# A change to a kernel

A Trainium2 kernel in raw Bass. Each change is traced through the code before it is run; then its result is given, and at the end why.

## The inputs

From the reference program:

~~~python
D_MODEL = 2048
BATCH = 1
SEQ = 128
DEPTH = 1
DEC_BATCH = 1
DEC_SEQ = 512
PAST_LEN = 128
GRID_W = 64
N_MOD = 6
EPS = 1e-6
GLA_HEADS = 4
GLA_DK = D_MODEL // 16
GLA_DV = D_MODEL // 8
GLA_KW = GLA_HEADS * GLA_DK
GLA_VW = GLA_HEADS * GLA_DV
GLA_RANK = 16
GLA_TAU = 16.0
GLA_CHUNK = 64
SWA_HEADS = 16
SWA_KV_HEADS = 4
SWA_GROUP = SWA_HEADS // SWA_KV_HEADS
SWA_HEAD_DIM = 64
SWA_QW = SWA_HEADS * SWA_HEAD_DIM
SWA_KVW = SWA_KV_HEADS * SWA_HEAD_DIM
WINDOW = 128
SWA_BLOCK = 128
ROPE_BASE = 10000.0
N_EXPERTS = 16
EXPERT_FF = D_MODEL // 2
CAPACITY_FACTOR = 2
IN_WIDTHS = (GLA_KW, GLA_KW, GLA_VW, GLA_VW, GLA_RANK, GLA_RANK, SWA_QW, SWA_KVW, SWA_KVW, D_MODEL, D_MODEL)
IN_DIM = 2 * GLA_KW + 2 * GLA_VW + 2 * GLA_RANK + SWA_QW + 2 * SWA_KVW + 2 * D_MODEL
kernel_name = 'hybrid_gla_swa_ec_diffusion_step'
~~~

The reference program's inputs, by name, type and shape:

~~~text
x_prompt: float32 [1, 128, 2048]
x_sample: float32 [1, 512, 2048]
state_gla_fwd: float32 [1, 1, 4, 128, 256]
state_gla_bwd: float32 [1, 1, 4, 128, 256]
cache_k: float32 [1, 1, 128, 4, 64]
cache_v: float32 [1, 1, 128, 4, 64]
c: float32 [1, 2048]
c_ctx: float32 [2048]
w_mod: float32 [1, 2048, 12288]
b_mod: float32 [1, 12288]
g_norm1: float32 [1, 2048]
w_in: float32 [1, 2048, 8736]
w_dec_f: float32 [1, 16, 512]
b_dec_f: float32 [1, 512]
w_dec_b: float32 [1, 16, 512]
b_dec_b: float32 [1, 512]
g_gla: float32 [1, 1024]
attn_sink: float32 [1, 16]
w_branch_a: float32 [1, 1024, 2048]
w_branch_b: float32 [1, 1024, 2048]
w_out: float32 [1, 2048, 2048]
g_norm2: float32 [1, 2048]
w_router: float32 [1, 2048, 16]
w_exp_gate: float32 [1, 16, 2048, 1024]
w_exp_up: float32 [1, 16, 2048, 1024]
w_exp_down: float32 [1, 16, 1024, 2048]
g_final: float32 [2048]
~~~

## The kernel

This version passes the check below. Parts that the changes do not touch are left out, as marked.

~~~python
from contextlib import ExitStack
import numpy as np
import concourse.bass as bass
from concourse import mybir
F32 = mybir.dt.float32
F32R = mybir.dt.float32r
I32 = mybir.dt.int32
U32 = mybir.dt.uint32
ALU = mybir.AluOpType
ACT = mybir.ActivationFunctionType
AX = mybir.AxisListType
ds = bass.ds
P = 128
D = 2048
KT = D // P
LAT, CTX = 512, 128
TOK = LAT + CTX
NT = TOK // P
EPS = 1e-6
BANK = 512
GH, GK, GV, RANK = 4, 128, 256, 16
# ... lines 22 to 27 left out
NE, FF = 16, 1024
FT = FF // P
CAP_L = 2 * LAT // NE
CAP_C = 2 * CTX // NE
CAP = CAP_L + CAP_C
COL_GV = 2 * GH * GK
COL_GR = COL_GV + GH * GV
COL_GA = COL_GR + GH * GV
COL_SQ = COL_GA + 2 * RANK
COL_SKV = COL_SQ + SH * HD
COL_GATE_A = COL_SKV + 2 * SKV * HD
COL_GATE_B = COL_GATE_A + D
GA_TILES = 3
SLOTS = 4
SLOT = 2048
# ... lines 43 to 59 left out
    return 2 * m + 1
EXP_G = 3 * 8
X1_BANKS = (5, 6, 7, 2, 3, 4)
# ... lines 63 to 69 stand in the diff
GRANULES_BY = (2, 4, 4, 4)
DVE_SQUARES = (2, 4)
SP = 4
AHEAD = 3
P_A = 0
P_GATE = P_A + 9 * KT
P_OUT = P_GATE + 4 * 48
MOD_ROWS = [[r for r in range(48) if 3 + 24 * (r // 24) + r % 24 * 21 // 24 == k] for k in range(48)]
GATE_PIECES = ((0, KT), (KT, 8), (KT + 8, KT), (2 * KT + 8, 8))
P_EXP = P_OUT + 4 * KT
# ... lines 80 to 92 left out
    before = np.where(i[None, :] >= i[:, None], 0.0, -1e30)
    after = np.where(i[None, :] <= i[:, None], 0.0, -1e30)
# ... lines 95 to 108 left out
U_PLACE = [(5, 0, 3, 0), (6, 0, 4, 0), (5, 1, 3, 0), (6, 1, 4, 0), (5, 0, 7, 3), (6, 0, 8, 4), (5, 1, 7, 3),
# ... lines 110 to 113 left out
        self.eng, self.sem, self.base, self.n = eng, sem, 0, 0
    def step(self, ins):
        ins.then_inc(self.sem, 1)
        self.n += 1
        self.eng.wait_ge(self.sem, self.base + self.n)
# ... lines 119 to 126 left out
def build(nc, T):
# ... lines 128 to 132 left out
    w_eg = T["w_exp_gate"][0].rearrange("e (g p k) n -> e g p k n", p=P, k=2)
    w_eu = T["w_exp_up"][0].rearrange("e (g p k) n -> e g p k n", p=P, k=2)
    w_ed = T["w_exp_down"][0].rearrange("e (k p) n -> e p k n", p=P)
# ... lines 136 to 145 left out
    with ExitStack() as ctx:
        def sb(name, shape, dt=F32):
            return ctx.enter_context(nc.sbuf_tensor(name, shape, dt))
        def sem(name):
            return ctx.enter_context(nc.semaphore(name))
        ps = ctx.enter_context(nc.psum_tensor("ps", [P, 8, BANK], F32))
        cst = sb("cst", [P, C_END])
        ring = sb("ring", [P, SLOTS, SLOT])
        hT = sb("hT", [P, KT, TOK])
        ar_at = nc.sbuf_base
        ar = sb("ar", [P, 30288])
        modc = sb("modc", [P, BANK])
        cond32 = sb("cond32", [P, KT, 32])
        stat = sb("stat", [P, 2 * NT])
        decay = sb("decay", [P, 4, NCH])
        rs_gla = sb("rs_gla", [P, NT * GH])
        sink = sb("sink", [P, SH])
# ... lines 163 to 169 stand in the diff
        part = decay
        fixT = soft[:, 0, 0:2, :].rearrange("p a b -> p (a b)").rearrange("p (b c) -> p b c", c=2)
        ident = cst[:, C_ID:C_ID + P]
        def area(at, *dims):
            n = int(np.prod(dims))
            v = ar[:, at:at + n]
            if len(dims) == 2:
                v = v.rearrange("p (a b) -> p a b", a=dims[0])
            if len(dims) == 3:
                v = v.rearrange("p (a b c) -> p a b c", a=dims[0], b=dims[1])
            return v
        def split_area(name, at, *dims):
            return nc.alloc_sbuf_tensor_at(name, [P, *dims], F32R, offset=ar_at + 4 * at)
        def hT_area(at, n):
            return hT[:, :, :].rearrange("p k t -> p (k t)")[:, at:at + n]
        modrow = area(29264, 2, BANK)
        junk, junk2 = area(8 * D, D), area(10752, D)
# ... lines 187 to 241 left out
        gt2 = area(28240, D)
# ... lines 243 to 249 left out
        tkT = area(27488, 2, ROWS)
        tkD = area(27584, 2, 16)
        tkI = area(27616, 16)
        aff_sums = area(27632, NT, 16)
        flip = cst[0:CAP_L, C_FLIP:C_FLIP + CAP_L]
# ... lines 255 to 279 stand in the diff
        mr_a, mr_d, s_mT, mb_ld, rows_ld, h_m = (
            sem("mod_rows_by_act"), sem("mod_rows_by_dve"),
            sem("mod_rows_transposed_then_summed"), sem("mod_bias"), sem("rows_loaded"), sem("h_modulated"))
# ... lines 283 to 310 left out
        n2_sq, n2_h, n2_tr, n2_cp, n2_st, lg_pe = (sem("x1_squares_summed_then_rooted"), sem("xs_normed"), sem("x1_transposed"),
                                                   sem("x1T_copied"), sem("x1_scaled_stored"), sem("logits_by_chunk"))
        af_e, af_r, af_tr, af_cp, tk_d, tk_tr, tk_cp = (sem("aff_exp"), sem("aff_rows"), sem("aff_transposed"),
                                                        sem("aff_copied"), sem("topk"), sem("topk_transposed"), sem("topk_ready"))
        gi_cp, xs_ld, xs_tr = sem("gather_index"), sem("xs_then_last_rows_gathered"), sem("xs_transposed")
        hd_s, hd_r, hd_tr, hd_cp, ye_r, ye_st = (
            sem("gate_silu"), sem("hidden_then_last_rows_summed"), sem("hidden_transposed"), sem("hidden_copied_then_last_squares_summed"),
            sem("expert_out"), sem("expert_added"))
        y_ld, y_sq, y_r = [sem(f"states_then_y_loaded{t}") for t in range(NT)], sem("y_rooted"), sem("y_ready")
# ... lines 320 to 324 left out
        def gate_split(sp, n, q, lo, hi):
            first = GATE_PIECES[q][0]
            def mod_sums(k):
                dve = sp.eng
                for r in MOD_ROWS[first + k]:
                    m, kk = r // 4, r % 4
# ... lines 331 to 390 left out
        def copy_pT(act, u):
            for i, _ in enumerate(unit_keys(units[u][0])[1]):
# ... lines 393 to 396 left out
                act.activation(pT_of(u, i), ps[:, turned_bank(n), :], ACT.Copy).then_inc(pt_cp, 1)
        def copy_o(act, u):
            t, g = units[u]
            act.wait_ge(pv_pe, u + 1)
            act.activation(swT[:, 2 * g:2 * g + 2, t * P:(t + 1) * P],
# ... lines 402 to 410 stand in the diff
            else:
                eng.wait_ge(piece_used, last + (SP + 1))
        class Split:
            def __init__(self, eng, high):
                self.eng, self.high = eng, high
            def pieces(self, first, turn, granule, gturn, src, lo, hi, beside=None):
                for k in range(lo, hi):
                    s, g = (first + k) % SP, granule(k) if callable(granule) else granule + k // 4
                    raw = ring[:, g % SLOTS, :].rearrange("p (k n) -> p k n", k=4)[:, k % 4, :]
                    if self.high:
                        if k % 4 == 0:
                            self.eng.wait_ge(slot_ready[g % SLOTS], gturn * 16 + 16 * (g // SLOTS + 1))
                        self.eng.wait_ge(piece_used, turn + (first + k + 1))
                        self.eng.activation(spW[:, s, 0, :], raw, ACT.Copy)
                        self.eng.activation(spX[:, s, 0, :], (src[k] if type(src) is dict else src[:, k, :]), ACT.Copy).then_inc(piece_high, 1)
                    else:
                        self.eng.wait_ge(piece_high, turn + (first + k + 1))
# ... lines 428 to 475 left out
        def _(sync):
            def load(g, src, dst=None):
                first, turn = g
# ... lines 479 to 485 left out
            def k2(v):
                return v.rearrange("p (k n) -> p k n", k=2)
            for t in range(NT):
                sync.dma_start(xrow[:, t, :], x_of[t]).then_inc(x_ld[t], 16)
            for m in (1, 0):
                for q in range(SECTIONS):
                    for j in range(4):
                        cols = slice(m * D + q * BANK, m * D + (q + 1) * BANK)
# ... lines 494 to 504 left out
            loaded = {"W": 0, "M": 0}
            for at, (kind, i) in enumerate(CHUNK_ORDER):
                block, j = loaded[kind] // 4, loaded[kind] % 4
                loaded[kind] += 1
                col = (0, BANK, 2 * BANK, 3 * BANK, COL_GR, COL_GR + BANK, COL_SKV, COL_SQ, COL_SQ + BANK)[i]
# ... lines 510 to 513 left out
            with sync.Fori(0, 4) as n:
                for j in range(12):
                    w, at = (w_a, w_b)[j // 6], j % 6
                    if at < 4:
                        src = w_in[:, 4 * at:4 * at + 4, ds(n * BANK + (COL_GATE_A, COL_GATE_B)[j // 6], BANK)]
                    else:
                        src = w[:, 4 * (at - 4):4 * (at - 4) + 4, ds(n * BANK, BANK)]
                    load((G_GATE + gate_place(j), n * 24), src, k4)
                    cols = ds(n * BANK + 5 * D, BANK) if j >= 8 else ds(n * (2 * BANK) + (3 * D + j // 4 * BANK), BANK)
                    load((G_GATE + mod_place(j), n * 24), w_mod[:, 4 * (j % 4):4 * (j % 4) + 4, cols], k4)
# ... lines 524 to 538 stand in the diff
            sync.wait_ge(piece_used, SP + P_EXP)
            for j in range(2, 5):
                expert(0, j)
# ... lines 542 to 555 stand in the diff
            sync.wait_ge(y_sto, 16 * (NT + 2))
        @block.gpsimd
        def _(pool):
            pool.dma_start(cst[:, 0:P], T["consts"][:, 0:P]).then_inc(rows_ld, 16)
            for at, src in ((0, T["c"][0]), (KT, T["c_ctx"]), (2 * KT, T["b_mod"][0, 0:2 * D]), (4 * KT, T["g_norm1"][0])):
                rows = src.rearrange("(k p) -> k p", p=P)
                pool.dma_start(cond[at:at + rows.shape[0], :], rows).then_inc(rows_ld, 16)
            def mod_load(dst, who, part, s, n=P):
                pool.dma_start(dst, row_bcast(mod_dram[who, part * D:(part + 1) * D], n)).then_inc(s, 16)
# ... lines 565 to 567 left out
            for who in range(2):
                pool.dma_start(mod_dram[who:who + 1, 2 * D:6 * D], T["b_mod"][0:1, 2 * D:6 * D]).then_inc(mb_ld, 16)
# ... lines 570 to 585 left out
            def load_state(s):
                h, dr = s // 2, s % 2
                src = T["state_gla_bwd" if dr else "state_gla_fwd"][0, 0, h]
# ... lines 589 to 641 left out
            for half in range(4):
                cols = slice(half * BANK, (half + 1) * BANK)
# ... lines 644 to 664 left out
            def store_x1(n):
                pool.wait_ge(wo_ev, NT * (n + 1))
                cols = slice(n * BANK, (n + 1) * BANK)
                pool.dma_start(y_dram.rearrange("(t p) d -> p t d", p=P)[:, :, cols], x1[:, :, cols]).then_inc(x1_st, 16)
            def store_scaled(n):
                pool.wait_ge(x1_sc, NT * (n + 1))
                cols = slice(n * BANK, (n + 1) * BANK)
# ... lines 672 to 720 left out
            with pool.Fori(0, NE - 2) as e:
# ... lines 722 to 727 left out
                pool.tensor_copy(sidx[:, :], idxT[0:CAP, ds(e, 1)]).then_inc(pool_step, 1)
# ... lines 729 to 735 left out
            pool.wait_ge(xs_tr, NE)
# ... lines 737 to 740 left out
            pool.wait_ge(pool_step, NE)
            gather(idxT[0:CAP, NE:NE + 1])
# ... lines 743 to 749 stand in the diff
                pool.dma_start(y_of[t], yrow[t]).then_inc(y_sto, 16)
            pool.wait_ge(y_sto, 16 * NT)
            pool.wait_ge(y_r, NT + 1)
            pool.indirect_dma_start(x_out[0], bass.IndirectOffsetOnAxis(ap=sidx[0:CAP_L, :], axis=0), last_rows[0:CAP_L, :], None)\
                .then_inc(y_sto, 16)
            pool.wait_ge(y_r, NT + 2)
            pool.indirect_dma_start(x_out[1], bass.IndirectOffsetOnAxis(ap=gidx[0:CAP_C, :], axis=0), last_prompt[0:CAP_C, :],
                                    None).then_inc(y_sto, 16)
        @block.tensor
        def _(pe):
            def slot(first, turn):
                s = first % SLOTS
                pe.wait_ge(slot_ready[s], turn * 16 + 16 * (first // SLOTS + 1))
                return ring[:, s, :]
            pe.sem_inc(slot_used, SLOTS)
            pe.sem_inc(piece_used, SP)
# ... lines 766 to 1066 left out
            for u, (t, g) in enumerate(units):
                _, blocks = unit_keys(t)
                first = first_block[u]
# ... lines 1070 to 1111 left out
            def mod_sum(n, part, bank_copied=None):
# ... lines 1113 to 1116 left out
                for i in range(4):
                    cols = slice(i % 2 * 2 * P, (i % 2 + 1) * 2 * P)
# ... lines 1119 to 1163 left out
            def x1_transposes(c, t):
                i = NT * c + t
                pe.wait_ge(x1_sc, i + 1)
                bank = X1_BANKS[i % 6]
# ... lines 1168 to 1217 left out
            def turned_rows(i, v):
                pe.transpose(ps[0:CAP_L, 7, i * ROWS:(i + 1) * ROWS], v[0:ROWS, 0:CAP_L], ident[0:ROWS, 0:ROWS]).then_inc(tk_tr, 1)
            def prompt_rows(i, v):
                return pe.matmul(ps[CAP_L:CAP, 7, i * ROWS:(i + 1) * ROWS], v[0:ROWS, 0:CAP_C], ident[0:ROWS, 0:ROWS],
                                 start=True, stop=True)
            pe.wait_ge(tk_d, 1)
            turned_rows(0, vals)
            prompt_rows(0, vals)
            pe.wait_ge(tk_d, 2)
            turned_rows(1, idxf)
            pe.wait_ge(tk_d, 3)
            pe.matmul(ps[0:CAP_L, 6, 0:2 * NE], flip, tkT[0:CAP_L, :, NE:2 * NE], start=True, stop=True).then_inc(tk_tr, 1)
# ... lines 1230 to 1302 stand in the diff
            def x_copies(t):
                for q in range(4):
                    act.wait_ge(h_tr, 4 * t + q + 1)
                    act.activation(hT[:, 4 * q:4 * q + 4, t * P:(t + 1) * P],
                                   ps[:, q, :].rearrange("p (k t) -> p k t", k=4), ACT.Copy).then_inc(h_cp, 1)
# ... lines 1308 to 1315 left out
            def mod_rows(section):
                act.wait_ge(slot_used, SLOTS + 4 * section + 4)
                act.activation(modrow[:, 0, :], ps[:, 7, :], ACT.Copy).then_inc(mr_a, 1)
# ... lines 1319 to 1583 left out
            def copy_x1T(c):
                for t in range(NT):
                    i = NT * c + t
                    act.wait_ge(n2_tr, i + 2)
                    act.activation(x1T[c][:, :, t * P:(t + 1) * P],
                                   ps[:, X1_BANKS[i % 6], :].rearrange("p (k t) -> p k t", k=4), ACT.Copy).then_inc(n2_cp, 1)
# ... lines 1590 to 1592 left out
            act.wait_ge(lg_pe, 1)
            act.activation(x1T[3][:, :, TOK:TOK + 2], kept[:, :, :], ACT.Copy)
            copy_x1T(3)
            act.wait_ge(n2_sq, 1)
            act.activation(stat[:, NT:2 * NT], stat[:, 0:NT], ACT.Sqrt, scale=1.0 / D, bias=epsb[:, :]).then_inc(n2_sq, 1)
            act.wait_ge(lg_pe, 4)
            act.activation(lgT[:, LAT:TOK + 2], ps[:, 1, 0:CTX + 2], ACT.Copy).then_inc(lg_cp, 1)
            act.wait_ge(lg_pe, 5)
            act.activation(lgT[:, 0:LAT], ps[:, 0, :], ACT.Copy).then_inc(lg_cp, 1)
            act.wait_ge(af_e, 1)
# ... lines 1603 to 1673 stand in the diff
        def _(dve):
            ch = Chain(dve, dve_step)
# ... lines 1676 to 1684 left out
            dve.sem_inc(mT_free, 1)
            dve.sem_inc(ye_free, 1)
            dve.sem_inc(ye_r, 1)
# ... lines 1688 to 1819 left out
            def state_chain(s, lo, hi):
# ... lines 1821 to 1824 left out
                for u in range(lo, hi):
                    c = order[u]
                    bank, half, made, _ = U_PLACE[u]
# ... lines 1828 to 1837 left out
                    src, dst = (8, 9) if u == 1 else (u - 2, u - 1)
# ... lines 1839 to 1842 left out
            def out_copies(h):
                for i, b in enumerate((2, 1, 0)):
# ... lines 1845 to 1847 left out
                    src = ps[:, b, 0:n * GV].rearrange("p (t v) -> p t v", t=n)
# ... lines 1849 to 1983 left out
            def scale_x1(n, b):
                cols, who = slice(n * BANK, (n + 1) * BANK), b // 4
# ... lines 1986 to 2055 left out
            dve.tensor_copy(tkT[0:CAP_L], ps[0:CAP_L, 7, 0:2 * ROWS].rearrange("p (v c) -> p v c", v=2)).then_inc(tk_d, 1)
            dve.wait_ge(tk_d, 3)
            dve.wait_ge(tk_tr, 3)
            first, turned = tkT[0:CAP_L, :, 0:NE], ps[0:CAP_L, 6, 0:2 * NE].rearrange("p (v c) -> p v c", v=2)
            ch.step(dve.tensor_tensor(tkD[0:CAP_L], first, turned, ALU.subtract))
            ch.step(dve.scalar_tensor_tensor(tkI[0:CAP_L, :], tkD[0:CAP_L, 0, :], 0.0, tkD[0:CAP_L, 1, :], ALU.is_ge, ALU.mult))
            ch.step(dve.tensor_tensor(tkI[0:CAP_L, :], tkI[0:CAP_L, :], turned[:, 1, :], ALU.add))
            dve.tensor_copy(gidx[0:CAP_L, :], tkI[0:CAP_L, 0:1])
            dve.wait_ge(tk_tr, 4)
            dve.tensor_copy(gidx[CAP_L:CAP, :], ps[CAP_L:CAP, 7, 5 * NE:5 * NE + 1]).then_inc(gi_cp, 1)
            ch.step(dve.tensor_copy(tkT[CAP_L:CAP], ps[CAP_L:CAP, 7, 0:2 * ROWS].rearrange("p (v c) -> p v c", v=2)))
            dve.tensor_copy(idxT[0:CAP_L, 0:NE], tkI[0:CAP_L, 0:NE])
            dve.tensor_copy(idxT[CAP_L:CAP, 0:NE], tkT[CAP_L:CAP, 1, 2 * NE:]).then_inc(tk_cp, 1)
            ch.step(dve.tensor_scalar(tkP[0:CAP_C, :], ps[0:CAP_C, 7, 2 * ROWS + ROWS - 1:3 * ROWS], -float(LAT), None, ALU.add))
# ... lines 2070 to 2097 stand in the diff
                to = ye[0:CAP, :].rearrange("r (k m) -> r k m", k=2)[:, :, lo // 2:hi // 2]
# ... lines 2099 to 2114 stand in the diff
                r = stat[:, NT + t:NT + t + 1]
# ... lines 2116 to 2193 stand in the diff
INS = ["x_prompt", "x_sample", "state_gla_fwd", "state_gla_bwd", "cache_k", "cache_v", "c", "c_ctx", "w_mod", "b_mod",
       "g_norm1", "w_in", "w_dec_f", "b_dec_f", "w_dec_b", "b_dec_b", "g_gla", "attn_sink", "w_branch_a",
       "w_branch_b", "w_out", "g_norm2", "w_router", "w_exp_gate", "w_exp_up", "w_exp_down", "g_final"]
OUTS = [("y_prompt", (1, CTX, D)), ("y_sample", (1, LAT, D)), ("ns_fwd", (1, 1, GH, GK, GV)),
        ("ns_bwd", (1, 1, GH, GK, GV)), ("nk", (1, 1, CTX, SKV, HD)), ("nv", (1, 1, CTX, SKV, HD))]
def kernel(**inputs):
# ... lines 2200 to 2204 left out
    T = {name: nc.dram_tensor(name, a.shape, F32, kind="ExternalInput").ap() for name, a in arrays.items()}
    for name, shape in OUTS:
        T[name] = nc.dram_tensor(name, shape, F32, kind="ExternalOutput").ap()
# ... lines 2208 to 2210 left out
~~~

## The check

Each version is built for the chip and then run in the instruction-level simulator with its race detector on. The run must end, and the outputs must be finite and agree with the reference within bounds. A version can fail by a data race, a semaphore race, a deadlock, NaN or inf, wrong values, a read of memory that it has not written, or a refusal by the build. The simulator fills memory that was never written with NaN and refuses most reads of bytes that still belong to an earlier tile. The race detector takes semaphore waits and drains, with what follows from them, as order. Queue order serves between TensorE's matmuls and transposes, except in the row-tile case below; on another engine it does not order a compute instruction's write after an earlier compute instruction's read, whatever the distance. It also counts as data races, when nothing orders them, two engines on one PSUM bank and 32-partition quadrant, reads included; two matmuls from different row tiles of one tiling mode into one bank and quadrant; and two Pool instructions in which different Q7 cores both read or both write the same 16 partitions, the cores being counted from each operand's start partition. A wait on an engine's compute instruction covers its earlier compute instructions. Most reads of SBUF or PSUM bytes last written under another tensor's name are refused, padding included.

## Change 1, to the kernel above

~~~diff
--- before.py
+++ after.py
@@ -63,7 +63,7 @@
 XW = D + 16
 PLACE = (0, 3, 1, 4, 2)
 ROWS = 3 * 16
-ESLOTS = 8
+ESLOTS = 16
 TA, TB = 3 * P, TOK - 3 * P
 SECTIONS = 4
 X_TRANSPOSE = {0: (0, 1), 1: (2,), 2: (3,)}
@@ -163,7 +163,7 @@
         soft = sb("soft", [P, 2, 5, GRP])
         aff = sb("aff", [P, 1, NT + 1, 16])
         idxT = sb("idxT", [P, NE + 2], U32)
-        gateT = sb("gateT", [P, NE])
+        gateT = sb("gateT", [P, 2, NE])
         epsb = sb("epsb", [P, 1])
         gidx = sb("gidx", [CAP, 1], U32)
         sidx = sb("sidx", [CAP, 1], U32)
@@ -255,25 +255,27 @@
         vals, idxf = area(26496, CAP), area(26576, CAP)
         idxu = area(26656, CAP).bitcast(U32)
         xs = area(0, XW)
-        xsT = split_area("split_xsT", XW, 2, KT, CAP)
-        hidT = split_area("split_hidT", XW + 2560, 2, FT, CAP)
-        hid = area(XW + 3840, FF)
-        ye = area(XW + 4864, D)
-        spE = split_area("split_experts", XW + 6912, SP, 2, SLOT)
-        exp_slot = [ring[:, 0, :], ring[:, 1, :]] + [hT_area(i * SLOT, SLOT) for i in range(5)] + [area(XW + 6912 + SP * 2 * SLOT, SLOT)]
+        xsT = area(XW, KT, CAP)
+        hidT = area(XW + 1280, 4, 2 * CAP_L)
+        hidT_c = area(XW + 1792, 4, 48)
+        hid, hid_c = area(XW + 1984, BANK), area(XW + 1984 + BANK, BANK)
+        ye = area(XW + 3008, D)
+        ar_slot = [area(XW + 5056 + i * SLOT, SLOT) for i in range(9)]
+        exp_slot = [ring[:, 0, :], ring[:, 1, :]] + [hT_area(i * SLOT, SLOT) for i in range(5)] + ar_slot[4:] + ar_slot[:4]
         gfin = ring[:, 2, :]
         yrow = [area(0, D), arows, exp_slot[0], exp_slot[1], exp_slot[2]]
         y_part = ring[0:CAP, 3, :]
-        last_rows, last_prompt = area(XW, D), area(XW + 6912, D)
+        last_rows, last_prompt = exp_slot[3], exp_slot[4]
         tkP = area(27712, 1)
         s_cst = sem("consts_loaded")
         slot_ready = [sem(f"slot_ready{s}") for s in range(SLOTS)]
         slot_used = sem("slots_used")
-        exp_ready = [sem(f"expert_slot_ready{s}") for s in range(ESLOTS)]
+        exp_ready = [sem(f"expert_slots_ready{s}") for s in range(ESLOTS // 2)]
         piece_high, piece_ready, piece_used = sem("pieces_high"), sem("pieces_ready"), sem("pieces_used")
-        xs_first, up_half = sem("xs_first_transposed"), sem("up_half_product_then_last_banks")
-        mT_st, mT_free, mT_ld, xs_h, xs_l, hd_h = (sem("merged_stored"), sem("merged_free"), sem("merged_loaded"),
-                                                   sem("xs_high"), sem("xs_low"), sem("hidden_high_then_last_rows_squared"))
+        exp_used = sem("expert_weights_used")
+        xs_first, up_half = sem("xs_first_transposed"), sem("gate_then_prompt_products_then_last_banks")
+        mT_st, mT_free, mT_ld, xs_cp, hd_h = (sem("merged_stored"), sem("merged_free"), sem("merged_loaded"),
+                                              sem("xs_copied"), sem("last_rows_squared"))
         s_condT, s_condS, s_cond0, s_bg, s_eps = (sem("cond_transposed"), sem("cond_silu"), sem("cond_cleared"),
                                                   sem("cond_bias_copied"), sem("eps_set_then_squares_by_dve"))
         s_mT_rd, first_high = sem("mod_rows_read"), sem("first_weights_high")
@@ -402,9 +404,19 @@
                            ps[:, 6, 0:2 * P].rearrange("p (c q) -> p c q", c=2), ACT.Copy).then_inc(pv_cp, 1)
         def parts(*places):
             return [(k, ps[:, b, at * CAP:(at + n) * CAP].rearrange("p (k t) -> p k t", k=n)) for k, b, at, n in places]
-        xs_parts = parts((0, 0, 0, 6), (6, 1, 0, 6), (12, 2, 0, 4))
+        xs_parts = parts((0, 7, 0, 6), (6, 0, 0, 6), (12, 1, 0, 4))
         first_xs_parts = parts((0, 4, 0, 6), (6, 5, 0, 6), (12, 6, 0, 4))
-        hid_parts = parts((0, 2, 0, 4), (4, 3, 0, 4))
+        hid_parts = [(hidT[:, 0:2, :], ps[:, 3, 0:2 * P].rearrange("p (q r) -> p q r", q=2)),
+                     (hidT[:, 2:4, :], ps[:, 1, 0:2 * P].rearrange("p (q r) -> p q r", q=2)),
+                     (hidT_c, ps[:, 2, 0:4 * 48].rearrange("p (q r) -> p q r", q=4))]
+        down_order = [h * 4 + q for q in range(4) for h in range(2)]
+        def exp_loaded(b, j):
+            g = EXP_G * b + j
+            return exp_ready[g % ESLOTS // 2], 32 * (g // ESLOTS + 1)
+        def exp_piece(b, j):
+            return exp_slot[(EXP_G * b + j) % ESLOTS]
+        half_rows = [slice(h * CAP_L, (h + 1) * CAP_L) for h in range(2)]
+        quarter_rows = [slice(32 * g, 32 * g + CAP_C) for g in range(4)]
         def bank_done(eng, done, before, b, last):
             if b < 4:
                 eng.wait_ge(done, before * 4 + (b + 1))
@@ -524,15 +536,16 @@
             with sync.Fori(0, 4) as n:
                 for j in range(4):
                     load((G_OUT + j, n * 4), w_out[:, 4 * j:4 * j + 4, ds(n * BANK, BANK)], k4)
-            def expert(e, j):
-                sync.wait_ge(piece_ready, e * EXP_G + (P_EXP + j + 1 - ESLOTS))
+            def expert(n, g):
+                if type(n) is not int or 2 * EXP_G * n + g >= ESLOTS:
+                    sync.wait_ge(exp_used, n * (2 * EXP_G) + (g + 1 - ESLOTS))
                 sync.sem_inc(loads_issued, 1)
-                at, out = ds(e, 1), exp_slot[j % ESLOTS]
+                at, j, s = ds(n * 2 + g // EXP_G, 1), g % EXP_G, g % ESLOTS
                 if j < 16:
-                    src = (w_eg, w_eu)[j // 8][at, j % 8, :, :, :].squeeze(0)
-                    sync.dma_start(k2(out), src).then_inc(exp_ready[j % ESLOTS], 16)
+                    src = (w_eg, w_eu)[j % 2][at, j // 2, :, :, :].squeeze(0)
+                    sync.dma_start(k2(exp_slot[s]), src).then_inc(exp_ready[s // 2], 16)
                 else:
-                    sync.dma_start(out, w_ed[at, :, j - 16, :].squeeze(0)).then_inc(exp_ready[j % ESLOTS], 16)
+                    sync.dma_start(exp_slot[s], w_ed[at, :, down_order[j - 16], :].squeeze(0)).then_inc(exp_ready[s // 2], 16)
             sync.wait_ge(slot_used, SLOTS + G_OUT + 16)
             for j in range(2):
                 expert(0, j)
@@ -542,14 +555,17 @@
             sync.wait_ge(x1_sc, 4 * NT)
             for j in range(5, 7):
                 expert(0, j)
+            sync.wait_ge(lg_pe, 5)
+            for j in range(7, 12):
+                expert(0, j)
             sync.wait_ge(xs_ld, 16)
-            with sync.Fori(0, NE - 1) as e:
-                for j in range(7, EXP_G):
-                    expert(e, j)
-                for j in range(7):
-                    expert(e + 1, j)
-            for j in range(7, EXP_G):
-                expert(NE - 1, j)
+            for j in range(12, ESLOTS):
+                expert(0, j)
+            with sync.Fori(0, NE // 2 - 1) as n:
+                for g in range(ESLOTS, 2 * EXP_G + ESLOTS):
+                    expert(n, g)
+            for g in range(ESLOTS, 2 * EXP_G):
+                expert(NE // 2 - 1, g)
             sync.wait_ge(kv_st, 32)
             for dr in range(2):
                 sync.wait_ge(st_out[dr], 16 * GH)
@@ -743,7 +759,7 @@
             pool.wait_ge(gi_cp, NE + 1)
             pool.indirect_dma_start(y_part, None, y_dram, bass.IndirectOffsetOnAxis(ap=sidx[:, :], axis=0)).then_inc(xs_ld, 16)
             for t in range(2, NT):
-                pool.wait_ge(piece_ready, (NE - 1) * EXP_G + (P_EXP + 16 + t - 2 + 1))
+                pool.wait_ge(exp_used, (NE - 1) * EXP_G + (10, 10, 12)[t - 2])
                 load_y(t)
             for t in range(NT):
                 pool.wait_ge(y_r, t + 1)
@@ -1230,73 +1246,114 @@
             mm = prompt_rows(1, idxf)
             mm = pe.transpose(ps[0:CAP_C, 7, 2 * ROWS:3 * ROWS], idxf[0:ROWS, 0:CAP_C], ident[0:ROWS, 0:ROWS])
             mm.then_inc(tk_tr, 1)
-            def xs_transposes(lo, hi, done, bank=0):
+            def xs_transposes(lo, hi, done, banks=(7, 0, 1)):
                 for k in range(lo, hi):
                     col = k % 2 * (D // 2) + k // 2 * P
-                    mm = pe.transpose(ps[:, bank + k // 6, (k % 6) * CAP:(k % 6 + 1) * CAP], ye[0:CAP, col:col + P],
+                    mm = pe.transpose(ps[:, banks[k // 6], (k % 6) * CAP:(k % 6 + 1) * CAP], ye[0:CAP, col:col + P],
                                       ident[0:CAP, 0:CAP])
                 mm.then_inc(done, 1)
             def hid_transposes(half):
-                for k in range(4):
-                    col = (4 * half + k) * P
-                    mm = pe.transpose(ps[:, 2 + half, k * CAP:(k + 1) * CAP], hid[0:CAP, col:col + P], ident[0:CAP, 0:CAP])
+                for q in (2 * half, 2 * half + 1):
+                    mm = pe.transpose(ps[:, (3, 1)[half], q % 2 * P:(q % 2 + 1) * P], hid[:, q * P:(q + 1) * P], ident)
+                mm.then_inc(hd_tr, 1)
+            def prompt_hid_transposes():
+                for q in range(4):
+                    mm = pe.transpose(ps[:, 2, q * 48:(q + 1) * 48], hid_c[64:112, q * P:(q + 1) * P], ident[64:112, 64:112])
                 mm.then_inc(hd_tr, 1)
             pe.wait_ge(af_cp, 1)
             for i, (lo, hi, done) in enumerate(((0, 6, tk_tr), (6, 12, xs_first), (12, KT, xs_tr))):
                 pe.wait_ge(n2_h, i + 1)
-                xs_transposes(lo, hi, done, 4)
-            def expert_pe(e, last):
-                def gate_up(j, n, kks):
-                    bank, k0, s = 2 * (j // 8), 2 * (j % 8), j % SP
-                    for kk in kks:
-                        k = k0 + kk
-                        for x, w in ((0, 0), (0, 1), (1, 0)):
-                            for i in n:
-                                col = kk * FF + i * BANK
-                                mm = pe.matmul(ps[0:CAP, bank + i, :], xsT[:, x, k, :], spE[:, s, w, col:col + BANK],
-                                               start=(k == 0 and x == w), stop=(k == KT - 1 and x == 1))
+                xs_transposes(lo, hi, done, (4, 5, 6))
+            def expert_pe(n, b, last):
+                e = n * 2 + b
+                def loaded(j):
+                    s, count = exp_loaded(b, j)
+                    pe.wait_ge(s, n * (32 * 2 * EXP_G // ESLOTS) + count)
+                def sample_pair(p, kind):
+                    w = exp_piece(b, 2 * p + kind)
+                    for k in (2 * p, 2 * p + 1):
+                        for h, rows in enumerate(half_rows):
+                            col = k % 2 * FF + h * BANK
+                            mm = pe.matmul(ps[rows, kind, :], xsT[:, k, 0:CAP_L], w[:, col:col + BANK],
+                                           start=(k == 0), stop=(k == KT - 1), skip_group_check=True)
                     return mm
-                pe.wait_ge(xs_l, e + 1)
-                for j in range(16):
-                    pe.wait_ge(piece_ready, e * EXP_G + (P_EXP + j + 1))
-                    if j < 15:
-                        gate_up(j, (0, 1), (0, 1)).then_inc(piece_used, 1)
+                def prompt_pair(p):
+                    for k in (2 * p, 2 * p + 1):
+                        for g, rows in enumerate(quarter_rows):
+                            col = k % 2 * FF + g % 2 * BANK
+                            mm = pe.matmul(ps[rows, 2, :], xsT[:, k, CAP_L:CAP], exp_piece(b, 2 * p + g // 2)[:, col:col + BANK],
+                                           start=(k == 0), stop=(k == KT - 1), skip_group_check=True)
+                    return mm
+                for p in range(8):
+                    if p % 3 == 0:
+                        pe.wait_ge(xs_cp, e * 3 + (p // 3 + 1))
+                    loaded(2 * p)
+                    if p < 7:
+                        sample_pair(p, 0)
+                        sample_pair(p, 1)
+                        prompt_pair(p).then_inc(exp_used, 2)
                     else:
-                        gate_up(j, (0,), (0, 1)).then_inc(up_half, 1)
-                        gate_up(j, (1,), (0, 1)).then_inc(piece_used, 1)
-                pe.wait_ge(hd_r, 2 * e + 1)
-                hid_transposes(0)
-                pe.wait_ge(hd_s, e + 1)
+                        sample_pair(p, 0).then_inc(up_half, 1)
+                        prompt_pair(p).then_inc(up_half, 1)
+                        sample_pair(p, 1).then_inc(exp_used, 2)
                 if not last:
                     pe.wait_ge(n2_h, e + 4)
-                    xs_transposes(0, 12, xs_first)
-                pe.wait_ge(hd_r, 2 * e + 2)
+                    xs_transposes(0, 6, xs_first)
+                pe.wait_ge(hd_r, e * 3 + 2)
+                hid_transposes(0)
+                if not last:
+                    pe.wait_ge(hd_s, e * 2 + 1)
+                    xs_transposes(6, 12, xs_first)
+                pe.wait_ge(hd_r, e * 3 + 3)
                 hid_transposes(1)
+                prompt_hid_transposes()
                 pe.wait_ge(ye_r, e + 1)
-                if last:
-                    pe.wait_ge(y_sq, 2)
-                def down(k, n, x, w):
-                    return pe.matmul(ps[0:CAP, 4 + n, :], hidT[:, x, k, :], spE[:, (16 + k) % SP, w, n * BANK:(n + 1) * BANK],
-                                     start=(k == 0 and x == w), stop=(k == FT - 1 and x == 1))
-                for k in range(FT):
-                    pe.wait_ge(piece_ready, e * EXP_G + (P_EXP + 16 + k + 1))
-                    if k % 4 == 0:
-                        pe.wait_ge(hd_cp, 2 * e + (k // 4 + 1))
-                    if last and k == FT - 1:
-                        for n in range(4):
-                            for x, w in ((0, 0), (0, 1), (1, 0)):
-                                mm = down(k, n, x, w)
-                            mm.then_inc(up_half, 1)
-                    else:
-                        for x, w in ((0, 0), (0, 1), (1, 0)):
-                            for n in range(4):
-                                mm = down(k, n, x, w)
-                        mm.then_inc(piece_used, 1)
-                    if k == 0 and not last:
-                        xs_transposes(12, KT, xs_tr)
-            with pe.Fori(0, NE - 1) as e:
-                expert_pe(e, False)
-            expert_pe(NE - 1, True)
+                def sample_down(i, c):
+                    k, w = down_order[i], exp_piece(b, 16 + i)
+                    for h, rows in enumerate(half_rows):
+                        col = (2 * h + c) * BANK
+                        mm = pe.matmul(ps[rows, 4 + c, :], hidT[:, k % 4, half_rows[k // 4]], w[:, col:col + BANK],
+                                       start=(i == 0), stop=(i == FT - 1), skip_group_check=True)
+                    return mm
+                def prompt_down(i):
+                    k, w = down_order[i], exp_piece(b, 16 + i)
+                    for g, rows in enumerate(quarter_rows):
+                        mm = pe.matmul(ps[rows, 6, :], hidT_c[:, k % 4, k // 4 * 32:k // 4 * 32 + CAP_C], w[:, g * BANK:(g + 1) * BANK],
+                                       start=(i == 0), stop=(i == FT - 1), skip_group_check=True)
+                    return mm
+                pe.wait_ge(hd_cp, e * 3 + 1)
+                loaded(16)
+                for i in range(2):
+                    sample_down(i, 0)
+                    sample_down(i, 1)
+                pe.wait_ge(hd_cp, e * 3 + 2)
+                if not last:
+                    xs_transposes(12, KT, xs_tr)
+                for i in range(2, FT - 2 if last else FT):
+                    if i % 2 == 0:
+                        loaded(16 + i)
+                    sample_down(i, 0)
+                    sample_down(i, 1)
+                    if i == 2:
+                        pe.wait_ge(hd_cp, e * 3 + 3)
+                    prompt_down(i - 2).then_inc(exp_used, 1)
+                if not last:
+                    for i in range(FT - 2, FT):
+                        prompt_down(i).then_inc(exp_used, 1)
+                    return
+                loaded(16 + FT - 2)
+                for i in range(FT - 4, FT):
+                    mm = prompt_down(i)
+                mm.then_inc(up_half, 1)
+                for c in range(2):
+                    for i in range(FT - 2, FT):
+                        mm = sample_down(i, c)
+                    mm.then_inc(up_half, 1)
+            with pe.Fori(0, NE // 2 - 1) as n:
+                for b in range(2):
+                    expert_pe(n, b, False)
+            expert_pe(NE // 2 - 1, 0, False)
+            expert_pe(NE // 2 - 1, 1, True)
         @block.scalar
         def _(act):
             ch = Chain(act, act_step)
@@ -1603,71 +1660,49 @@
             act.activation(aff[:, 0, 0:NT], aff[:, 0, 0:NT], ACT.Exp).then_inc(af_e, 1)
             act.wait_ge(x1_st, 16 * 4)
             act.wait_ge(n2_st, 16 * 6)
-            def copy_xs(lo, hi):
-                for dst, src in xs_parts[lo:hi]:
-                    a = act.activation(xsT[:, 0, dst:dst + src.shape[1], :], src, ACT.Copy)
-                a.then_inc(xs_h, 1)
-            def copy_hid(e, half):
-                act.wait_ge(hd_tr, 2 * e + (half + 1))
-                dst, src = hid_parts[half]
-                act.activation(hidT[:, 0, dst:dst + 4, :], src, ACT.Copy).then_inc(hd_h, 1)
-            def split_expert(e, lo, hi):
-                for j in range(lo, hi):
-                    s = j % SP
-                    act.wait_ge(exp_ready[j % ESLOTS], e * (16 * EXP_G // ESLOTS) + 16 * (j // ESLOTS + 1))
-                    act.wait_ge(piece_used, e * EXP_G + (P_EXP + j + 1))
-                    act.activation(spE[:, s, 0, :], exp_slot[j % ESLOTS], ACT.Copy).then_inc(piece_high, 1)
-            split_expert(0, 0, AHEAD)
+            def copy_xs(part):
+                dst, src = part
+                act.activation(xsT[:, dst:dst + src.shape[1], :], src, ACT.Copy).then_inc(xs_cp, 1)
+            def copy_hid(e, part):
+                act.wait_ge(hd_tr, e * 3 + (part + 1))
+                dst, src = hid_parts[part]
+                act.activation(dst, src, ACT.Copy).then_inc(hd_cp, 1)
+            def silu(e):
+                act.wait_ge(up_half, e * 2 + 1)
+                act.activation(hid, ps[:, 0, :], ACT.Silu).then_inc(hd_s, 1)
+                act.wait_ge(up_half, e * 2 + 2)
+                act.activation(hid_c[64:112, :], ps[0:48, 2, :], ACT.Silu).then_inc(hd_s, 1)
             for i, done in enumerate((tk_tr, xs_first, xs_tr)):
                 act.wait_ge(done, 1 if i else 5)
-                dst, src = first_xs_parts[i]
-                act.activation(xsT[:, 0, dst:dst + src.shape[1], :], src, ACT.Copy).then_inc(xs_h if i else af_cp, 1)
+                copy_xs(first_xs_parts[i])
             def y_square(t):
                 act.wait_ge(y_ld[t], 16 * GH // 2 + 16 if t < 4 else 16)
-                if t < 2:
-                    act.wait_ge(ye_r, NE)
-                    junk = ps[:, 4:8, :]
-                else:
-                    act.wait_ge(hd_cp, 2 * NE)
-                    junk = ps[:, 0:4, :]
+                act.wait_ge(hd_cp, 3 * NE)
+                junk = ps[:, 0:4, :]
                 ch.step(act.activation(junk.rearrange("p b n -> p (b n)"), yrow[t], ACT.Square, accum_out=stat[:, t:t + 1]))
                 act.activation(stat[:, NT + t:NT + t + 1], stat[:, t:t + 1], ACT.Sqrt, scale=1.0 / D,
                                bias=epsb[:, :]).then_inc(y_sq, 1)
             def expert_act(e, last):
-                split_expert(e, AHEAD, 13)
-                act.wait_ge(piece_used, e * EXP_G + (SP + P_EXP + 8))
-                act.activation(hid[0:CAP, :], ps[0:CAP, 0:2, :].rearrange("p b n -> p (b n)"), ACT.Silu).then_inc(hd_s, 1)
+                silu(e)
+                for part in range(3):
+                    copy_hid(e, part)
                 if last:
-                    split_expert(e, 13, 16)
-                    y_square(0)
-                    split_expert(e, 16, 17)
-                    y_square(1)
-                    split_expert(e, 17, 19)
-                else:
-                    split_expert(e, 13, 19)
-                copy_hid(e, 0)
-                copy_hid(e, 1)
-                if last:
-                    split_expert(e, 19, 21)
-                    for t in range(2, NT):
+                    for t in range(NT):
                         y_square(t)
-                        split_expert(e, 19 + t, 20 + t)
                     return
-                act.wait_ge(xs_first, e + 2)
-                copy_xs(0, 2)
-                split_expert(e, 19, 20)
+                for i in range(2):
+                    act.wait_ge(xs_first, e * 2 + (i + 2))
+                    copy_xs(xs_parts[i])
                 act.wait_ge(xs_tr, e + 2)
-                copy_xs(2, 3)
-                split_expert(e, 20, EXP_G)
-                split_expert(e + 1, 0, AHEAD)
+                copy_xs(xs_parts[2])
             with act.Fori(0, NE - 1) as e:
                 expert_act(e, False)
             expert_act(NE - 1, True)
-            for n in range(4):
-                act.wait_ge(hd_r, 2 * NE + n + 1)
+            for i, n in enumerate((0, 2, 1, 3)):
+                act.wait_ge(hd_r, 3 * NE + i + 1)
                 act.activation(ps[0:CAP, n, :], ye[0:CAP, n * BANK:(n + 1) * BANK], ACT.Square,
                                accum_out=part[0:CAP, n, 0:1]).then_inc(hd_h, 1)
-            act.wait_ge(hd_cp, 2 * NE + 1)
+            act.wait_ge(hd_cp, 3 * NE + 1)
             act.activation(part[0:CAP, 1, 1:2], part[0:CAP, 0, 1:2], ACT.Sqrt, scale=1.0 / D,
                            bias=epsb[0:CAP, :]).then_inc(hd_h, 1)
         @block.vector
@@ -2070,28 +2105,28 @@
             dve.memset(idxT[:, NE:NE + 1], 0).then_inc(tk_cp, 1)
             dve.wait_ge(tk_cp, 2)
             dve.tensor_copy(idxT[0:CAP_C, NE:NE + 1], tkP[0:CAP_C, :]).then_inc(tk_cp, 1)
-            dve.tensor_tensor(gateT[0:CAP_L, :], first[:, 0, :], turned[:, 0, :], ALU.max)
-            dve.tensor_copy(gateT[CAP_L:CAP, :], tkT[CAP_L:CAP, 0, 2 * NE:]).then_inc(tk_cp, 1)
-            def low_xs(some_parts):
-                for dst, src in some_parts:
-                    n = src.shape[1]
-                    a = dve.tensor_tensor(xsT[:, 1, dst:dst + n, :], src, xsT[:, 0, dst:dst + n, :].bitcast(F32),
-                                          ALU.subtract)
-                return a
-            def hid_product(half):
-                cols = slice(half * BANK, (half + 1) * BANK)
-                dve.tensor_tensor(hid[0:CAP, cols], hid[0:CAP, cols], ps[0:CAP, 2 + half, :], ALU.mult).then_inc(hd_r, 1)
-            def low_hid(e, half):
-                dve.wait_ge(hd_h, 2 * e + (half + 1))
-                dst, src = hid_parts[half]
-                dve.tensor_tensor(hidT[:, 1, dst:dst + 4, :], src, hidT[:, 0, dst:dst + 4, :].bitcast(F32),
-                                  ALU.subtract).then_inc(hd_cp, 1)
-            def low_expert(e, lo, hi):
-                for j in range(lo, hi):
-                    s = j % SP
-                    dve.wait_ge(piece_high, e * EXP_G + (P_EXP + j + 1))
-                    dve.tensor_tensor(spE[:, s, 1, :], exp_slot[j % ESLOTS], spE[:, s, 0, :].bitcast(F32), ALU.subtract)\
-                       .then_inc(piece_ready, 1)
+            ch.step(dve.memset(gateT[:, 1, :], 0.0))
+            for rows in half_rows:
+                dve.tensor_tensor(gateT[rows, 0, :], first[:, 0, :], turned[:, 0, :], ALU.max)
+            dve.tensor_copy(gateT[quarter_rows[2], 1, :], tkT[CAP_L:CAP, 0, 2 * NE:])
+            dve.tensor_copy(gateT[quarter_rows[3], 1, :], tkT[CAP_L:CAP, 0, 2 * NE:]).then_inc(tk_cp, 1)
+            def hid_products(e, col):
+                dve.wait_ge(hd_s, e * 2 + 2)
+                v = hid_c[64:112, :]
+                dve.scalar_tensor_tensor(v, v, gateT[64:112, 1, col], ps[64:112, 2, :], ALU.mult, ALU.mult).then_inc(hd_r, 1)
+                dve.wait_ge(exp_used, e * EXP_G + 16)
+                for half in range(2):
+                    v = hid[:, half * 2 * P:(half + 1) * 2 * P]
+                    dve.scalar_tensor_tensor(v, v, gateT[:, 0, col], ps[:, 1, half * 2 * P:(half + 1) * 2 * P],
+                                             ALU.mult, ALU.mult).then_inc(hd_r, 1)
+            def sample_rows(h, c):
+                lo = (2 * h + c.start) * BANK
+                cols = slice(lo, lo + (c.stop - c.start) * BANK)
+                src = ps[half_rows[h], 4 + c.start:4 + c.stop, :].rearrange("p b n -> p (b n)")
+                return dve.tensor_tensor(ye[0:CAP_L, cols], src, gt2[0:CAP_L, cols], ALU.mult)
+            def prompt_rows(g):
+                cols = slice(g * BANK, (g + 1) * BANK)
+                return dve.tensor_tensor(ye[CAP_L:CAP, cols], ps[quarter_rows[g], 6, :], gt2[CAP_L:CAP, cols], ALU.mult)
             def norm_xs(lo, hi):
                 def halves(v):
                     return v[0:CAP, lo:hi].rearrange("r (m k) -> r k m", k=2)
@@ -2099,16 +2134,10 @@
                 dve.scalar_tensor_tensor(to, halves(xs), xs[0:CAP, D:D + 1], halves(arows), ALU.mult, ALU.add).then_inc(n2_h, 1)
             dve.wait_ge(br_ld, 64)
             dve.wait_ge(ga_is, 1)
-            low_expert(0, 0, 2)
             dve.wait_ge(xs_ld, 16)
             norm_xs(0, 768)
             norm_xs(768, 1536)
             norm_xs(1536, D)
-            dve.wait_ge(af_cp, 2)
-            low_xs(first_xs_parts[:1]).then_inc(xs_l, 1)
-            low_expert(0, 2, AHEAD)
-            dve.wait_ge(xs_h, 2)
-            low_xs(first_xs_parts[1:])
             def y_scale(t):
                 dve.wait_ge(gf_ld, 16)
                 dve.wait_ge(y_sq, t + 1)
@@ -2116,78 +2145,53 @@
                 ch.step(dve.reciprocal(r, r))
                 dve.scalar_tensor_tensor(yrow[t], yrow[t], r, gfin, ALU.mult, ALU.mult).then_inc(y_r, 1)
             def last_expert_dve(e):
-                low_expert(e, AHEAD, 17)
-                y_scale(0)
-                low_expert(e, 17, 18)
-                dve.wait_ge(hd_s, e + 1)
-                dve.wait_ge(up_half, e + 1)
-                hid_product(0)
-                dve.wait_ge(piece_used, e * EXP_G + (SP + P_EXP + 16))
-                hid_product(1)
-                low_hid(e, 0)
-                low_expert(e, 18, 19)
-                low_hid(e, 1)
-                low_expert(e, 19, 20)
-                y_scale(1)
-                for t in range(2, NT):
-                    low_expert(e, 18 + t, 19 + t)
-                    if t > 2:
-                        y_scale(t - 1)
-                low_expert(e, 23, EXP_G)
-                y_scale(NT - 1)
+                hid_products(e, slice(e, e + 1))
+                for t in range(NT):
+                    y_scale(t)
                 dve.wait_ge(ye_free, e + 1)
                 dve.wait_ge(xs_ld, 16 * (NE + 1))
-                def add_part(n):
+                def add_part(i, n):
                     cols = slice(n * BANK, (n + 1) * BANK)
-                    dve.wait_ge(ye_r, NE + n + 1)
+                    dve.wait_ge(ye_r, NE + i + 1)
                     dve.tensor_tensor(ye[0:CAP, cols], ye[0:CAP, cols], y_part[:, cols], ALU.add).then_inc(hd_r, 1)
-                for n in range(4):
-                    cols = slice(n * BANK, (n + 1) * BANK)
-                    dve.wait_ge(up_half, NE + n + 1)
-                    dve.scalar_tensor_tensor(ye[0:CAP, cols], ps[0:CAP, 4 + n, :], gateT[0:CAP, e:e + 1], gt2[0:CAP, cols],
-                                             ALU.mult, ALU.mult).then_inc(ye_r, 1)
-                    if n:
-                        add_part(n - 1)
-                add_part(3)
-                dve.wait_ge(hd_r, 2 * NE + 4)
+                quarters = (0, 2, 1, 3)
+                dve.wait_ge(up_half, 2 * NE + 1)
+                for g in range(4):
+                    prompt_rows(g)
+                for i, n in enumerate(quarters):
+                    if i % 2 == 0:
+                        dve.wait_ge(up_half, 2 * NE + 2 + i // 2)
+                    sample_rows(n // 2, slice(n % 2, n % 2 + 1)).then_inc(ye_r, 1)
+                    if i:
+                        add_part(i - 1, quarters[i - 1])
+                add_part(3, 3)
+                dve.wait_ge(hd_r, 3 * NE + 4)
                 for n in range(2):
                     cols = slice(2 * n * BANK, 2 * (n + 1) * BANK)
                     a = dve.tensor_tensor(last_rows[0:CAP, cols], ye[0:CAP, cols], gfin[0:CAP, cols], ALU.mult)
                 ch.step(a)
-                dve.wait_ge(hd_h, 2 * NE + 4)
+                dve.wait_ge(hd_h, 4)
                 dve.tensor_reduce(part[0:CAP, 0, 1:2], part[0:CAP, :, 0:1].rearrange("p c t -> p t c"), AX.X, ALU.add)\
                    .then_inc(hd_cp, 1)
-                dve.wait_ge(hd_h, 2 * NE + 5)
+                dve.wait_ge(hd_h, 5)
                 r = part[0:CAP, 1, 1:2]
                 ch.step(dve.reciprocal(r, r))
                 v = last_rows[0:CAP_L, :]
                 dve.tensor_scalar(v, v, r[0:CAP_L, :], None, ALU.mult).then_inc(y_r, 1)
                 dve.tensor_scalar(last_prompt[0:CAP_C, :], last_rows[CAP_L:CAP, :], r[CAP_L:CAP, :], None, ALU.mult).then_inc(y_r, 1)
             def expert_dve(e):
-                low_expert(e, AHEAD, 10)
                 dve.wait_ge(xs_ld, e * 16 + 32)
                 dve.wait_ge(ye_free, e + 1)
                 norm_xs(0, D)
-                low_expert(e, 10, 18)
-                dve.wait_ge(hd_s, e + 1)
-                dve.wait_ge(up_half, e + 1)
-                hid_product(0)
-                dve.wait_ge(piece_used, e * EXP_G + (SP + P_EXP + 16))
-                hid_product(1)
-                low_hid(e, 0)
-                low_expert(e, 18, 19)
-                low_hid(e, 1)
-                dve.wait_ge(xs_h, 2 * e + 3)
-                low_xs(xs_parts[:2])
-                low_expert(e, 19, 20)
-                dve.wait_ge(xs_h, 2 * e + 4)
-                low_xs(xs_parts[2:]).then_inc(xs_l, 1)
-                low_expert(e, 20, EXP_G)
-                low_expert(e + 1, 0, AHEAD)
-                dve.wait_ge(piece_used, e * EXP_G + (SP + P_EXP + EXP_G))
+                hid_products(e, ds(e, 1))
+                dve.wait_ge(exp_used, e * EXP_G + EXP_G)
+                dve.wait_ge(xs_tr, e + 2)
                 dve.wait_ge(g2_ld, 32)
-                dve.scalar_tensor_tensor(ye[0:CAP, :], ps[0:CAP, 4:8, :].rearrange("p b n -> p (b n)"),
-                                         gateT[0:CAP, ds(e, 1)], gt2[0:CAP, :], ALU.mult, ALU.mult).then_inc(ye_r, 1)
+                for g in range(4):
+                    prompt_rows(g)
+                for h in range(2):
+                    a = sample_rows(h, slice(0, 2))
+                a.then_inc(ye_r, 1)
             with dve.Fori(0, NE - 1) as e:
                 expert_dve(e)
             last_expert_dve(NE - 1)
~~~

### Trace

1. Hunks in order.
 - Constants: `ESLOTS` becomes 16.
 - `gateT` becomes [128, 2, 16].
 - Areas: `xsT`, `hidT`, `hidT_c`, `hid`, `hid_c`, `ye` and nine `ar_slot` pieces replace the split buffers; `last_rows` and `last_prompt` move to slots 3 and 4.
 - Semaphores: eight `exp_ready`, each for a slot pair; `exp_used` and `xs_cp` are new; `xs_h` and `xs_l` go.
 - `xs_parts` moves to banks 7, 0, 1; `hid_parts` uses banks 3, 1, 2.
 - Sync: `expert(n, g)` waits on `exp_used`; slots 7 to 11 load after `lg_pe` 5.
 - Pool: `load_y` waits on `exp_used`.
 - PE: gate in bank 0, up in bank 1, prompt in bank 2, down in banks 4 to 6, plain fp32.
 - ACT: silu, three hidden copies, three xs copies. DVE: gated products, output rows, the tail.

2. Space in `ar`. XW = 2064. `xsT` is 2064 to 3344, `hidT` 3344 to 3856, `hidT_c` to 4048, `hid` to 4560, `hid_c` to 5072, `ye` to 7120, and nine slots run to 25552. The old slots ended at 27408, so nothing grows past the array. Slots 7 to 11 cover 15312 to 25552 and load after `lg_pe` 5. What occupied those bytes (x1T among others) is defined in lines left out, so nothing is concluded.

3. Slot turns. Does a pair's count stay unambiguous? `exp_loaded` gives `32 * (g // ESLOTS + 1)`, plus 96 per n; 48 pieces over 16 slots is three turns of 32, which matches. The reload of g = 16 waits for `exp_used` ≥ 48n + 1, reached only after PE's wait on the pair's 32. For n = 7, g = 47 waits for 336 + 32 = 368, which is expert 15's first four pairs, at j = 7; g = 31 is j = 7 and uses the same slot 15. The counts agree. `load_y` for slots 0 and 1 waits for 370, after j = 8 and 9 (g = 32, 33, slots 0 and 1); slot 2 waits for 372. Those are the last users.

4. Layout of the products. Prompt rows g = 0, 1 take gate halves and g = 2, 3 up halves. ACT copies `ps[0:48, 2, :]` to `hid_c[64:112, :]`, so gate row 0 meets up row 64 and gate row 32 meets up row 96. Rows 16 to 31 hold older PSUM contents. Is that harmful? `gateT[:, 1, :]` is cleared first and filled only on rows 64:80 and 96:112, so finite leftovers become 0, and `prompt_down` reads only columns 0:16 and 32:48. Bank 2 was written on all 128 partitions by earlier stages as far as the printed lines suggest; the exact earlier write is left out.

5. Group starts. Four prompt groups open in bank 2, one per quadrant. The Trainium skill's PSUM page states that `first_mm` clears one bank on the quadrants written, so they do not clear each other. The sample halves cover quadrants 0-1 and 2-3. Banks 4 to 6 follow the same pattern. `skip_group_check` is on all of them.

6. Operands. `hid_c` and `gateT` in the product both start at partition 64. `sample_rows` has one PSUM and one SBUF input. Transposes from `hid_c[64:112]` use `ident[64:112, 64:112]`, rows 64 up, into bank 2, while neighbouring transposes with K = 128 go to bank 1. No two row tiles share a bank there.

7. PSUM reuse inside expert e. Bank 0: ACT's silu signals `hd_s` 2e + 1, and PE waits for it before `xs_transposes(6, 12)`. Bank 3: rewritten after earlier `hd_cp` waits. Bank 1: `hid_transposes(1)` waits for `hd_r` 3e + 3, after both product halves; `xs_transposes(12, KT)` waits for `hd_cp` 3e + 2. Bank 2: DVE's `hd_r` 3e + 1 precedes the prompt transposes. Banks 4 to 6: `ye_r` e + 1. These close.

8. PSUM reuse across experts. At the end of expert 0 the next xs sits in bank 7 (k 0 to 5), bank 0 (k 6 to 11) and bank 1 (k 12 to 15). ACT runs `copy_xs` for the three parts, raising `xs_cp` from 3 to 4, 5, 6. Then PE starts expert 1:
 `if p % 3 == 0: pe.wait_ge(xs_cp, e * 3 + (p // 3 + 1))`
 At p = 0 this is `xs_cp` ≥ 4, so only the copy out of bank 7 is known done. `sample_pair(0, 0)` then writes bank 0 with `start=True` and `sample_pair(0, 1)` writes bank 1. The copy out of bank 0 is `xs_cp` 5, awaited at p = 3; that out of bank 1 is `xs_cp` 6, awaited at p = 6.

9. Does another line order them? ACT does `copy_hid` parts 0 to 2 (`hd_cp` 3) and only then the xs copies. PE's last ACT wait in expert 0 is `hd_cp` 3, earlier on ACT's queue than the copies. After it come `loaded(...)` waits, whose DMAs were issued on `exp_used`, raised by PE itself. `n2_h` e + 4 and `ye_r` e + 1 were waited for before the down product; `ye_r` 2, raised after DVE's `exp_used` 24 wait, is waited for only later in expert 1. DVE never waits on `xs_cp`. So no chain leads from copies 2 and 3 to the p = 0 matmuls.

10. Expert 0 is unaffected: its xs came through `first_xs_parts` in banks 4, 5, 6, and down waits come after p = 6. A middle trip, e = 7, waits for 22 while bank 0's copy is 23 and bank 1's is 24: the same gap. Trip e = 15 likewise (46 against 47 and 48).

11. Tail. `hd_r` reaches 48 + 4, `hd_h` counts 4 and 5, `hd_cp` 49; `up_half` 33, 34, 35 match one prompt and two sample increments. `quarters` (0, 2, 1, 3) pairs with c = 0 then c = 1. No deadlock shows.

12. Weighing. The gap in step 8 is present on every schedule as a missing order: ACT reads banks 0 and 1 on all quadrants while PE's matmuls write the same banks. In time the down product may hide it, but the detector counts only waits and drains, with what follows from them. Were the overlap real, k 6 to 15 would also be corrupted. It is first met at expert 1. The forecast is a data race on PSUM; the unseen occupants of 15312 to 25552 are a lesser risk of the same kind.

Verdict before the run: it fails with a data race (chance of passing: 8 in 100).

### Result

The version failed with a data race.

~~~text
PsumBankConflict: PSUM bank conflict (core 0): PE WRITE(ps) and the earlier Activation READ(ps) both use PSUM bank 0, partitions 0-31, and nothing orders them: the earlier instruction is Activation instruction #1315 and engine PE is only synchronized with Activation instructions through #1314.
Prior Instruction I-12074 : ACT Activation wait:S[xs_first_transposed]>=R[Activation_tmp_12071] out=[dt.float32@ar_set+2544:[[30288, 128], [1, 480]]] in=[dt.float32@ps_set:[[4096, 128], [1, 480]], 0, 1, 0] func=ActivationFunctionType.Copy  update:S[xs_copied]++1
Current Instruction I-8903 :  PE Matmult wait:S[expert_slots_ready4]>=R[PE_tmp_8821] out=[dt.float32@ps_set:[[4096, 64], [1, 512]]] in=[dt.float32@ar_set+17360:[[30288, 128], [1, 512]], dt.float32@ar_set+2064:[[30288, 128], [1, 64]]] start_tensor_calc=True stop_tensor_calc=False tile_size=(128, 64) tile_position=(0, 0) 
~~~

## Trying a fix

Step 8 found this fault. PE's write of bank 0 is `sample_pair(0, 0)` with b = 1, whose slot 8 gives `expert_slots_ready4`. ACT's #1315 is the 480-column copy of k 6 to 11; the wait for `xs_cp` 4 covers only #1314. Bank 1 has the same gap.

~~~diff
--- before.py
+++ after.py
@@ -1285,7 +1285,6 @@
                                            start=(k == 0), stop=(k == KT - 1), skip_group_check=True)
                     return mm
+                pe.wait_ge(xs_cp, e * 3 + 3)
                 for p in range(8):
-                    if p % 3 == 0:
-                        pe.wait_ge(xs_cp, e * 3 + (p // 3 + 1))
                     loaded(2 * p)
                     if p < 7:
~~~

All three copies, hence the reads of banks 7, 0 and 1, now precede the first gate and up matmuls. Each expert raises `xs_cp` by three, and the transposes they need are issued by PE before that wait, so no cycle arises; expert 0 finds 3 from the first parts. Expert 0 already ran through most reuse, but the tail, the left-out Pool waits and the numerical values remain unseen, and are the main risk. Chance of passing: 80 in 100.

The patched version passed the check.

The pass confirms that waiting for all three copies closes the race in banks 0 and 1; the patched version was not run on a chip. It is a cure that gives up the staged waits. After expert 0 they could not stand as written, since pair 0 already writes banks 0 and 1, which hold the second and third parts. In expert 0, whose parts lie in other banks, they were safe, and there the patch orders more than the fault needs. The forecast's "Each expert raises `xs_cp` by three" is false for the last: `expert_act` returns before its `copy_xs` calls.

## Why change 1 failed

The rule, from the check and the Trainium skill's PSUM page, is that two engines on one bank and quadrant need an order. On a chip an overlap raises `PSUM_COLLISION` and spoils the read.

Before the change, `pe.wait_ge(xs_l, e + 1)` protected these banks: for every expert after the first, DVE raised it only after all xs parts were read. Expert 0's xs lay in banks 4, 5, 6.

The trace in hindsight. Steps 8 and 9 decided it. The bank 1 pair found there was not reported, since the run ended at bank 0; the patched version's single wait covers both. Step 2 left the earlier occupants of 15312 to 25552 open, and step 4 rested on a guess about earlier writes to bank 2. The patched version keeps both arrangements and passed, so the check has no objection to either.

To carry over. When operands are staged in PSUM banks that later matmuls overwrite, check that the first write to each bank is ordered, by a wait or a chain of waits, after the last read of what was staged there, and not only after the copy of the operand slice being used. Splitting one wait into per-part waits can lose that order.
